# A change to a kernel

A Trainium2 kernel in Tile. Each change is traced through the code before it is run; then its result is given, and at the end why.

## The inputs

From the reference program:

~~~python
D_MODEL = 1024
BATCH = 1
SEQ = 128
DEPTH = 2
DEC_BATCH = 1
DEC_SEQ = 512
PAST_LEN = 128
GRID_W = 64
N_AH_LAYERS = (DEPTH + 1) // 2
N_ML_LAYERS = DEPTH // 2
A_HEADS = 4
A_KV_HEADS = 2
A_GROUP = A_HEADS // A_KV_HEADS
A_HEAD_DIM = 128
A_Q = A_HEADS * A_HEAD_DIM
A_KV = A_KV_HEADS * A_HEAD_DIM
Q_BLOCK = 128
ROPE_THETA = 10000.0
HY_CH = D_MODEL // 2
HY_BANDS = 8
HY_EMB = 1 + 2 * HY_BANDS
HY_W = 64
HY_TARGET = 1e-2
HY_FAST_PCT = 0.3
HY_SLOW_PCT = 1.5
HY_MAX_DECAY = math.log(HY_TARGET) / HY_FAST_PCT
HY_MIN_DECAY = math.log(HY_TARGET) / HY_SLOW_PCT
AH_IN = A_Q + 2 * A_KV + 3 * HY_CH
AH_OUT = A_Q + HY_CH
ML_HEADS = 8
ML_HEAD_DIM = D_MODEL // ML_HEADS
ML_W = ML_HEADS * ML_HEAD_DIM
ML_IN = 4 * ML_W + 4 * ML_HEADS
ML_CHUNK = 64
D_FF = 2816
NORM_EPS = 1e-6
NEG_BIG = -1e30
kernel_name = 'hybrid_diffusion_step'
~~~

The reference program's inputs, by name, type and shape:

~~~text
x_prompt: float32 [1, 128, 1024]
x_sample: float32 [1, 512, 1024]
cache_attn_k: float32 [1, 1, 128, 2, 128]
cache_attn_v: float32 [1, 1, 128, 2, 128]
state_mlstm_C: float32 [1, 1, 2, 8, 128, 128]
state_mlstm_n: float32 [1, 1, 2, 8, 128]
state_mlstm_m: float32 [1, 1, 2, 8]
c: float32 [1, 1024]
c_ctx: float32 [1024]
w_mod: float32 [2, 1024, 6144]
b_mod: float32 [2, 6144]
norm_mix_pre: float32 [2, 1024]
norm_mix_post: float32 [2, 1024]
norm_ffn_pre: float32 [2, 1024]
norm_ffn_post: float32 [2, 1024]
ffn_w_up: float32 [2, 1024, 5632]
ffn_conv_w: float32 [2, 3, 5632]
ffn_conv_b: float32 [2, 5632]
ffn_w_down: float32 [2, 2816, 1024]
ah_w_in: float32 [1, 1024, 2560]
ah_w_out: float32 [1, 1024, 1024]
attn_q_norm: float32 [1, 128]
attn_k_norm: float32 [1, 128]
hy_conv_w: float32 [1, 3, 1536]
hy_conv_b: float32 [1, 1536]
hy_w1: float32 [1, 17, 64]
hy_b1: float32 [1, 64]
hy_w2: float32 [1, 64, 64]
hy_b2: float32 [1, 64]
hy_w3: float32 [1, 64, 1024]
hy_b3: float32 [1, 1024]
hy_sin_freq: float32 [1, 2, 64]
hy_skip: float32 [1, 512]
ml_w_in: float32 [1, 1024, 4128]
ml_b_gates: float32 [1, 32]
ml_conv_w: float32 [1, 3, 2048]
ml_conv_b: float32 [1, 2048]
ml_head_norm: float32 [1, 1024]
ml_w_out: float32 [1, 1024, 1024]
~~~

## The kernel

This version passes the check below. Parts that the changes do not touch are left out, as marked.

~~~python
import math
from contextlib import ExitStack
import numpy as np
import concourse.bass as bass
import concourse.tile as tile
from concourse import mybir
from concourse._compat import with_exitstack
F32 = mybir.dt.float32
FR = mybir.dt.float32r
I32 = mybir.dt.int32
BF = mybir.dt.bfloat16
AF = mybir.ActivationFunctionType
ALU = mybir.AluOpType
AX = mybir.AxisListType
P = 128
D = 1024
KT = D // P
LS, LP = 512, 128
T = LS + LP
# ... lines 20 to 28 left out
HC = 512
HE = 17
HW = 64
# ... lines 32 to 49 left out
class Order:
# ... lines 51 to 64 left out
        self.slots = {k: [0.0] * n for k, n in self.cap.items()}
# ... lines 66 to 68 left out
        self.after = None
# ... lines 70 to 125 left out
    def side_after(self, *aps):
        self.after = self.avail(aps)
    def side_free(self, ap):
        self.after = self.last[ap.name][0]
    def spawn(self, gen, after=(), low=0.0, lead=None, urgent=False):
# ... lines 131 to 139 left out
        return t if all(k in self.ready for k in r) else None
# ... lines 141 to 176 left out
        assert w is not None, [(x[1].__name__, x[2]) for x in self.sides]
# ... lines 178 to 201 left out
    def gave(self, kind, ap):
        self.slots[kind].append(self.last[ap.name][0])
class Lane:
    def __init__(self, od, engine, key):
        self.od, self.engine, self.key = od, engine, key
    def cost(self, op, outs, ins, accum):
# ... lines 208 to 211 left out
        one = lambda a: a.free_size() == 1 and n > 1
# ... lines 213 to 253 left out
    def __init__(self, run, src=None, prep=None, hold=False, keys=(), away=False):
        self.run, self.src, self.prep, self.hold, self.keys = run, src, prep, hold, keys
# ... lines 256 to 262 left out
def hybrid_step(ctx: ExitStack, tc: tile.TileContext, A: dict, O: dict):
    od = Order()
# ... lines 265 to 270 left out
    rp = ctx.enter_context(tc.tile_pool(name="rp", bufs=11))
# ... lines 272 to 275 left out
    def const(shape, name, src=None, dt=F32):
# ... lines 277 to 280 left out
    def page(name, dt=F32):
        return pp.tile([P, 648], dt, tag="pg", name=name)
    def row(name, dt=F32):
        return rp.tile([P, D], dt, tag="row", name=name)
    def small(name, n, dt=F32):
        return sp.tile([P, 8], dt, tag="sm", name=name)[:, :n]
    def mm(name):
        t = mmp.tile([P, 1024], F32, tag="mm", name=name)
        od.got("mm", t)
        return t
    def aux(name):
        t = auxp.tile([P, 512], F32, tag="aux", name=name)
        od.got("aux", t)
        return t
    def MM(out, lhsT, rhs, start=True, stop=True):
        r = nc.tensor.matmul(out, lhsT, rhs, start=start, stop=stop)
        n = 1
        for d in rhs.shape[1:]:
            n *= d
        k = lhsT.shape[0] / P
        if rhs.dtype == FR:
            od.issue("PE", max(57.0, 0.4453 * n + 4.0), [out], [lhsT, rhs], 162.0, n / 2.4 * k)
        else:
            od.issue("PE", 2 * max(112.0, n / 1.2 + 4.0), [out], [lhsT, rhs], 165.0, n / 0.6 * k)
# ... lines 305 to 315 left out
    def V(name, i=0, n=1, p0=0, p1=P):
        o = VEC[name][0]
        return vec[p0:p1, o + i : o + i + n]
    def split(h, l, src, eng=None, copy=nc.scalar.copy):
        copy(h, src)
        (eng or nc.vector).tensor_tensor(l, src, h.bitcast(F32), op=ALU.subtract)
# ... lines 322 to 348 left out
    def fm_task(src, act, name, evac, needs=()):
# ... lines 350 to 358 left out
    def fm_head(specs, act, needs_a, needs_b):
# ... lines 360 to 372 left out
        def late(n):
            def run(w):
                m, o = n - n % 2, n % 2 * 512
                own = OWN and n == n_ - 1 and not o
                if own:
                    pl = st[m][:, 512:1024]
                else:
                    od.take("aux")
                    pl = aux(specs[n][1] + "l")
# ... lines 382 to 430 left out
    def tm_tasks(lhs, src, nk, groups, name, finish, prep=None, needs=lambda k, g: (), single=False, tail=False, own=None, stay=(), whole=False):
        out, held, away = [], {}, set()
        def cols(w, c):
# ... lines 434 to 436 left out
        def group(g, order):
            tiles, pss = groups[g], {}
# ... lines 439 to 510 left out
        for ps, c0, c1 in parts:
            nc.scalar.activation(z[:, c0:c1], ps, AF.Identity, bias=V(bname, m), scale=w(1))
        for ps, c0, c1 in parts:
# ... lines 514 to 525 left out
    def mod_shift(l, s, pt, bias):
# ... lines 527 to 530 left out
        src = m if bias else pt3
# ... lines 532 to 544 left out
        while len(early["tiles"]) < min(n, len(early["blocks"])):
            q = len(early["tiles"])
# ... lines 547 to 549 left out
            early["tiles"].append(t)
    def mod_early(l, s, whole):
# ... lines 552 to 565 left out
        def make(n, k):
            src = A["w_mod"][l, k * 256 : (k + 1) * 256, s * D + n * 512 : s * D + n * 512 + 512]
            src = src.rearrange("(j p) c -> p j c", p=P)
# ... lines 569 to 571 left out
            def run(w):
# ... lines 573 to 576 left out
                parts, c = ([early["tiles"][q]], sc) if whole else (w, scr)
# ... lines 578 to 593 left out
    def mod_section(l, s):
        def finish():
            yield
            if s not in (2, 5) and (l, s) in NOFOLD:
                yield "aux"
                pt = aux(f"modt{l}{s}")
                for k in range(KT):
                    for g in range(2):
                        MM(pt[:, 2 * k + g : 2 * k + g + 1], acc[g][:, k * P : (k + 1) * P], ones[:, 0:1])
                mod_shift(l, s, pt, True)
                return
            if s not in (2, 5):
                t, a, b = mw.tile([P, D], F32, tag="mw", name=f"modf{l}{s}"), slice(0, 64), slice(64, P)
# ... lines 607 to 611 left out
                od.side_after(t)
# ... lines 613 to 616 left out
                for k in range(KT):
                    MM(pt[:, 2 * k : 2 * k + 2], t[:, k * P : (k + 1) * P], V("half", 0, 2))
                mod_shift(l, s, pt, True)
                return
            for g in range(2):
                t = row(f"gate{l}{s}{g}")
# ... lines 623 to 625 left out
                od.side_after(low)
                for n in range(2):
                    c = slice(n * 512, n * 512 + 512)
                    yield "aux"
                    pb = aux(f"modp{l}{s}{g}{n}")
                    MM(pb, onesr, h[:, c], True, False)
                    MM(pb, onesr, low[:, c], False, True)
                    nc.vector.tensor_tensor(t[:, c], pb, gain[:, c], op=ALU.mult)
                    od.gave("aux", pb)
# ... lines 635 to 641 left out
        acc = [row(f"acc{l}{s}{g}") for g in range(2)]
        prod = None
        if (l, s) in PAGES:
            prod = [(page(f"modp{l}{s}{n}")[:, 0:512], slice(n * 512, n * 512 + 512)) for n in range(2)]
        elif (l, s) not in WHOLE:
            prod = [(row(f"modp{l}{s}"), slice(0, D))]
        if s in (2, 5):
# ... lines 649 to 652 left out
            gain = row(f"modn{l}{s}")
            src = A["post_mix" if s == 2 else "post_ffn"][l : l + 1, :]
            nc.sync.dma_start(gain, src.broadcast_to([P, D]))
        for k in range(KT):
            if k + 1 < KT:
# ... lines 658 to 660 left out
                w.append(load(k + 1))
            od.side_after(w[k])
            yield
            if k == 1 and s in (2, 5):
                for g, eng in enumerate((nc.vector, nc.gpsimd)):
# ... lines 666 to 672 left out
            else:
                nc.vector.scalar_tensor_tensor(acc[0], w[k], c[:, 0:1], acc[0], op0=ALU.mult, op1=ALU.add)
                for t, a in prod or [(w[k], slice(0, D))]:
                    nc.scalar.mul(t, w[k][:, a], c[:, 1:2])
                    nc.gpsimd.tensor_tensor(acc[1][:, a], acc[1][:, a], t, op=ALU.add)
        od.side_after(*acc)
        yield
        yield from finish()
# ... lines 681 to 686 left out
    def mod_chain(sections, keys):
        yield list(keys)
        for l, s in sections:
            yield from mod_section(l, s)
# ... lines 691 to 700 left out
    def pre_norm(xs, tiles, l, s, act, name, key, xn, pages):
        n = len(tiles)
        ss = small(name + "ss", n)
        for j, i in enumerate(tiles):
            od.side_after(xs[i])
# ... lines 706 to 709 left out
        for c in (slice(0, 512), slice(512, D)):
            for j, i in enumerate(tiles):
# ... lines 712 to 716 left out
        sh, gs = mods[l, s], mods[l, s + 1]
        t0 = tiles[0] * P
        runs = [(max(a, t0), min(b, t0 + n * P), g) for a, b, g in ((0, LS, 0), (LS, T, 1))]
        od.side_after(*[xn[i][:, 0:512] for i in tiles])
        yield
        for k in range(KT):
            yield "aux"
            ps = aux(f"{name}t{k}")
            for j, i in enumerate(tiles):
# ... lines 726 to 730 left out
            for a, b, g in runs:
                if a < b and k % 2 == 0:
                    nc.vector.tensor_scalar(y[:, a - t0 : b - t0], ps[:, a - t0 : b - t0], gs[:, k, g : g + 1],
                                            sh[:, k, g : g + 1], op0=ALU.mult, op1=ALU.add)
                elif a < b:
                    nc.scalar.activation(y[:, a - t0 : b - t0], ps[:, a - t0 : b - t0], AF.Identity,
                                         bias=sh[:, k, g : g + 1], scale=gs[:, k, g : g + 1])
            od.gave("aux", ps)
            c = slice(t0, t0 + n * P)
            split(h[:, c], low[:, c], y, nc.gpsimd if k % 2 else nc.vector,
                  nc.vector.tensor_copy if k % 2 else nc.scalar.copy)
# ... lines 742 to 745 left out
    def first_norm(xs, xT, tiles, junk):
        ss = small(f"x{tiles[0]}ss", len(tiles))
        for j, i in enumerate(tiles):
            od.side_after(xs[i])
# ... lines 750 to 753 left out
        for j, i in enumerate(tiles):
            nc.vector.tensor_scalar(xs[i], xs[i], r[:, j : j + 1], None, op0=ALU.mult)
        for i in tiles:
            od.side_after(xs[i])
# ... lines 758 to 761 left out
            for k in range(KT):
                (nc.vector.tensor_copy if i % 2 else nc.scalar.copy)(
                    xT[k][:, i * P : (i + 1) * P], ps[:, k * P : (k + 1) * P])
            od.gave("mm", ps)
            yield 0
            od.ready.add(("xT", i))
    def first_mod(xT, act):
        yield [("xT", i) for i in range(NTT)] + [("mod", 0, 0), ("mod", 0, 1)]
        sh, gs = mods[0, 0], mods[0, 1]
        act = act()
        for k in range(KT):
            y = xT[k]
            nc.vector.tensor_scalar(y[:, 0:LS], y[:, 0:LS], gs[:, k, 0:1], sh[:, k, 0:1], op0=ALU.mult, op1=ALU.add)
            nc.scalar.activation(y[:, LS:T], y[:, LS:T], AF.Identity, bias=sh[:, k, 1:2], scale=gs[:, k, 1:2])
# ... lines 776 to 783 left out
    def boundary(pss, tiles, l, s, xs, nxt, name, key, pages=None):
# ... lines 785 to 791 left out
        for j, i in enumerate(tiles):
            if nxt is not None and i >= ROWS:
                t[i] = mw.tile([P, D], F32, tag="mw", name=f"{name}t{i}")
            else:
                t[i] = row(f"{name}t{i}")
            nc.scalar.activation(junk, pss[i], AF.Square, accum_out=ss[:, j : j + 1])
            nc.vector.tensor_tensor(t[i], pss[i], mods[l, s, 0 if i < 4 else 1], op=ALU.mult)
            od.gave("mm", pss[i])
            yield 0
        od.side_after(ss)
        yield
        r = rsqrt(ss, n, 1.0 / D, name)
        for j, i in enumerate(tiles):
# ... lines 805 to 810 left out
        yield from pre_norm(xs, tiles, l + (s == 5), 3 if s == 2 else 0, nxt, name + "n", key, t, pages)
    def finish_last(pss, tiles, l, xs):
        i, j = tiles
        ss, v = small("lss", 3), small("lv", 2)
        ti, tj = row("lti"), row("ltj")
        junk = page("lj").bitcast(BF)[:, 0:D]
        yield [("mod", l, 5)]
        H = [slice(0, 512), slice(512, 1024)]
        gi, gj = (mods[l, 5, 0 if x < 4 else 1] for x in tiles)
        nc.scalar.activation(junk, pss[i], AF.Square, accum_out=ss[:, 0:1])
        nc.vector.tensor_tensor(ti, pss[i], gi, op=ALU.mult)
        for c in range(2):
            nc.scalar.activation(junk[:, H[c]], pss[j][c], AF.Square, accum_out=ss[:, c + 1 : c + 2])
            if c == 0:
                nc.vector.tensor_tensor(tj[:, H[0]], pss[j][0], gj[:, H[0]], op=ALU.mult)
# ... lines 826 to 828 left out
        for x, c in ((i, 1), (j, 0), (j, 1)):
            t, q = (ti, 0) if x == i else (tj, 1)
            if (x, c) == (j, 1):
                nc.vector.tensor_tensor(tj[:, H[1]], pss[j][1], gj[:, H[1]], op=ALU.mult)
# ... lines 833 to 841 left out
    C1 = 6.28125
    C2 = float(np.float32(np.float32(pi2 - C1) // 2.0**-22 * 2.0**-22))
    C3 = pi2 - C1 - C2
    PIB = float(np.nextafter(np.float32(np.pi), np.float32(0)))
    def sin_arg(ps, fname, bname, name):
        x = page(name + "x")[:HW, :T]
        k = page(name + "k")[:HW, :T]
        nc.vector.tensor_scalar(x, ps, V(bname, 0, 1, 0, HW), V(fname, 0, 1, 0, HW), op0=ALU.add, op1=ALU.mult)
        nc.vector.tensor_scalar(k, x, 1.0 / pi2, MAGIC, op0=ALU.mult, op1=ALU.add)
        nc.vector.tensor_scalar(k, k, MAGIC, None, op0=ALU.subtract)
        for cc in (C1, C2, C3):
            nc.vector.scalar_tensor_tensor(x, k, -cc, x, op0=ALU.mult, op1=ALU.add)
# ... lines 854 to 886 stand in the diff
        nc.gpsimd.memset(hh[1][HW:P, :T], 0.0)
        nc.gpsimd.memset(hh[1][HW : HW + 1, :T], 1.0)
        src, wt = z[:HE], w[:HE, 0:HW]
        for n, (fn, bn) in enumerate((("hf0", "hb1"), ("hf1", "hb2"))):
            yield "mm"
            ps = mm(f"hyp{n}")
            MM(ps[:HW, 0:512], wt, src[:, 0:512])
            MM(ps[:HW, 512:T], wt, src[:, 512:T])
            x = sin_arg(ps[:HW, 0:T], fn, bn, f"hys{n}")
            od.gave("mm", ps)
            od.side_after(x)
            yield
            h = hh[n]
            nc.scalar.activation(h[:HW, :T], x, AF.Sin)
            src, wt = h[:HW], w[:HW, HW : 2 * HW]
            yield
        hy["h"] = h
        od.ready.add("sin")
    hs, hd = [], []
    def filter_block(b):
        yield ["sin"]
        c = slice(0, HC)
        yield "mm"
        ps = mm(f"hyf{b}")
        for n in range(2):
            MM(ps[:, n * 512 : n * 512 + 512], hy["h"][:, block(b)], hy["w3"][:, n * 512 : n * 512 + 512])
        load_win(b + 2)
        fb = page(f"fb{b}")
        s_, d_ = page(f"hs{b}"), page(f"hd{b}")
        nc.scalar.copy(fb[:, c], ps[:, 512:1024])
        nc.vector.tensor_tensor(s_[:, c], ps[:, 0:512], fb[:, c], op=ALU.add)
        nc.vector.tensor_tensor(d_[:, c], ps[:, 0:512], fb[:, c], op=ALU.subtract)
        od.gave("mm", ps)
        nc.vector.tensor_tensor(s_[:, c], s_[:, c], hy["win"][b][:, c], op=ALU.mult)
        nc.gpsimd.tensor_tensor(d_[:, c], d_[:, c], hy["win"][b][:, c], op=ALU.mult)
        hs.append(s_)
        hd.append(d_)
    hy["win"] = {}
    def load_win(b):
# ... lines 926 to 937 stand in the diff
        ps = mm("gpp")
        for q, s_ in enumerate((hs[4], hd[4])):
            MM(ps[:, q * 512 : q * 512 + 512], hy["dfp"][:, q * P : (q + 1) * P], s_[:, 0:HC])
        nc.scalar.copy(hy["gp"], ps)
        od.gave("mm", ps)
        od.ready.add("G")
    def inline(gen):
        def run(_):
            for r in gen:
                if isinstance(r, str):
                    od.take(r)
                elif isinstance(r, list):
# ... lines 950 to 952 left out
    vx, vt, yv, mix = {}, {}, {}, {}
    def gated_value(i, z1, zv):
        vx[i] = page(f"vx{i}")
        nc.vector.tensor_tensor(vx[i][:, 0:T], z1[:, 0:T], zv[:, 0:T], op=ALU.mult)
        if not vt:
            for b in range(5):
                vt[b] = page(f"vt{b}")
        yield
        for bs in ((0, 1, 2, 3), (4,)):
            yield "aux"
            ps = aux(f"vxt{i}")
            for b in bs:
                TR(ps[:, b % 4 * P : b % 4 * P + P], vx[i][:, block(b)])
            for b in bs:
                nc.scalar.copy(vt[b][:, i * P : (i + 1) * P], ps[:, b % 4 * P : b % 4 * P + P])
            od.gave("aux", ps)
        od.ready.add(("vt", i))
    def load_idft():
# ... lines 971 to 988 stand in the diff
        ps = aux(f"iz{i}")
        for q in range(2):
            MM(ps[:, 0:P], yp[:, q * 256 + cl : q * 256 + cl + P], hy["dfp"][:, 256 + q * P : 256 + (q + 1) * P],
               q == 0, q == 1)
        nc.vector.scalar_tensor_tensor(vx[i][:, LS:T], vx[i][:, LS:T], V("hskip", i), ps[:, 0:P],
                                       op0=ALU.mult, op1=ALU.add)
        od.gave("aux", ps)
        od.ready.add(("y", i))
    def long_conv(hf):
        yield ["G", ("vt", 2 * hf), ("vt", 2 * hf + 1)]
        if hf == 0:
            load_idft()
        gp = hy["gp"]
        cols = slice(hf * 256, hf * 256 + 256)
        vp, yp = page(f"vp{hf}")[:, 0:512], page(f"yp{hf}")[:, 0:512]
        h0, h1 = slice(0, 256), slice(256, 512)
        yield "aux"
        ps = aux(f"vpp{hf}")
        for q, o in enumerate((h0, h1)):
            MM(ps[:, o], hy["dfp"][:, q * P : (q + 1) * P], vt[4][:, cols])
        nc.scalar.copy(vp, ps)
        od.gave("aux", ps)
        gr, gi = gp[:, cols], gp[:, 512 + cols.start : 512 + cols.stop]
        nc.vector.tensor_tensor(yp[:, h0], vp[:, h0], gr, op=ALU.mult)
        nc.gpsimd.tensor_tensor(yp[:, h1], vp[:, h0], gi, op=ALU.mult)
        nc.vector.tensor_tensor(vp[:, h0], vp[:, h1], gi, op=ALU.mult)
        nc.gpsimd.tensor_tensor(vp[:, h1], vp[:, h1], gr, op=ALU.mult)
# ... lines 1016 to 1045 stand in the diff
        nc.gpsimd.tensor_tensor(vx[i][:, 0:T], z[:, 0:T], vx[i][:, 0:T], op=ALU.mult)
        mix[4 + i] = vx[i]
        od.ready.add(("mix", 4 + i))
    at = {}
    def attn_setup():
        at["rope"] = page("rope")[:, 0:512].rearrange("p (i a b) -> p i a b", i=4, a=2)
        nc.sync.dma_start(at["rope"], A["rope"])
        at["qkg"] = row("qkg")[:, 0:768].rearrange("p (a b) -> p a b", a=6)
        nc.sync.dma_start(at["qkg"], A["qk_gain"])
        at["T"] = [page(f"qkT{h}") for h in range(NH + 2)]
        at["kc"] = const([P, 2 * P], "kc", A["cache_kT"])
        at["vv"] = [page(f"vv{i}") for i in range(3)]
        at["v"] = [at["vv"][i // 2][:, (i % 2) * 256 : (i % 2) * 256 + 256] for i in range(6)]
        nc.sync.dma_start(at["v"][5], A["cache_v"])
    def qkv_evac(ps, i):
        nc.scalar.copy(at["v"][i], ps[:, 768:1024])
        six = lambda x: x.rearrange("p (a b) -> p a b", a=6)
        yield [("mod", 0, 3 + EARLY)] + [("qk", j) for j in range(i - 1)]
        sq = row(f"qsq{i}")
# ... lines 1065 to 1072 left out
        od.gave("mm", ps)
# ... lines 1074 to 1077 left out
        else:
# ... lines 1079 to 1091 left out
            nc.vector.tensor_tensor(x1, x1, t, op=ALU.subtract)
            nc.vector.tensor_tensor(x2, x2, u, op=ALU.add)
        yield
        tk = slice(i * P, (i + 1) * P)
        for g in range(2):
# ... lines 1097 to 1100 left out
            for a in range(3):
                nc.scalar.copy(at["T"][3 * g + a][:, tk], pt[:, a * P : (a + 1) * P])
            od.gave("aux", pt)
# ... lines 1104 to 1106 left out
    def scores(kv, i, a):
        h, nm = 2 * kv + a, f"{2 * kv + a}{i}"
        tk = slice(i * P, (i + 1) * P)
        nk = 5 if i < 4 else 1
        ps = mm(f"s{nm}")
        q, k = at["T"][h][:, tk], at["T"][NH + kv]
        if i < 4:
            MM(ps[:, 0:512], q, k[:, 0:LS])
            MM(ps[:, 512:640], q, at["kc"][:, kv * P : (kv + 1) * P])
        else:
            MM(ps[:, 0:P], q, k[:, LS:T])
# ... lines 1118 to 1123 left out
        od.gave("mm", ps)
        return p, su, rr
    def attend():
# ... lines 1127 to 1129 left out
        def transposed(u, p):
# ... lines 1131 to 1136 left out
            nc.scalar.copy(pth[u][:, 0 : nk * P], pt[:, 0 : nk * P])
            od.gave("mm", pt)
        def values(u):
            kv, i, a = u
            nk = 5 if i < 4 else 1
            h, tk = 2 * kv + a, slice(i * P, (i + 1) * P)
            po = aux(f"po{kv}{i}{a}")
            for b in range(nk):
                v = at["v"][(b if b < 4 else 5) if i < 4 else 4]
                MM(po[:, 0:P], v[:, kv * P : (kv + 1) * P], pth[u][:, b * P : (b + 1) * P], b == 0, b == nk - 1)
# ... lines 1147 to 1149 left out
            nc.scalar.copy(mix[h][:, tk], po[:, 0:P])
            od.gave("aux", po)
# ... lines 1152 to 1170 left out
        for n, u in enumerate(units):
# ... lines 1172 to 1195 left out
    def up_specs(l, act, hid):
# ... lines 1197 to 1214 left out
        for j in range(NJ):
            specs.append((A["w_up"][l, j], f"g{l}{j}", gate(j)))
            specs.append((A["w_up"][l, NJ + j], f"u{l}{j}", value(j)))
        return specs
    NPRE, PREH = 5, 5
    def ffn(l, act, nxt, xs):
# ... lines 1221 to 1230 left out
        for t in tm_tasks(
# ... lines 1232 to 1236 left out
                prep=prep, tail=l == 1):
# ... lines 1238 to 1248 left out
    R = 40
# ... lines 1250 to 1252 left out
    def gates(parts):
        gi, gf = page("gi")[:R, :T], page("gf")[:R, :T]
        for pg, c0, c1 in parts:
            nc.scalar.activation(gi[:, c0:c1], pg[0:R], AF.Identity, bias=V("gb", 0, 1, 0, R))
            nc.scalar.activation(gf[:, c0:c1], pg[64 : 64 + R], AF.Identity, bias=V("gb", 0, 1, 64, 64 + R))
        od.spawn(gate_chain(gi, gf))
    def gate_chain(gi, gf):
# ... lines 1260 to 1265 left out
        mp, dm, ws = small("mp", 5)[:R], small("dm", 5)[:R], small("ws", 5)[:R]
# ... lines 1267 to 1272 left out
        nc.vector.scalar_tensor_tensor(lf, gf, 0.0, t1, op0=ALU.min, op1=ALU.subtract)
        f8, b8 = slice(0, 8), slice(32, 40)
        for rows, d in ((f8, lambda ap: ap), (b8, lambda ap: ap[:, ::-1])):
            nc.vector.tensor_tensor_scan(d(b_[rows]), d(cm[rows]), d(lf[rows]), 0.0, ALU.mult, ALU.add)
            nc.vector.tensor_tensor_scan(d(m_[rows, 0:LS]), d(lf[rows, 0:LS]), d(gi[rows, 0:LS]),
                                         V("m0", 0, 1, rows.start, rows.stop), ALU.add, ALU.max)
            nc.vector.tensor_tensor_scan(d(m_[rows, LS:T]), d(lf[rows, LS:T]), d(gi[rows, LS:T]), 0.0,
# ... lines 1280 to 1282 left out
        nc.sync.dma_start(O["new_m"][8:16, :], m_[32:40, LS : LS + 1])
        nc.vector.tensor_copy(mp[f8, 0:1], V("m0", 0, 1, 0, 8))
        nc.vector.tensor_copy(mp[f8, 1:4], m_[f8, 127:384:128])
        nc.vector.tensor_copy(mp[b8, 3:4], V("m0", 0, 1, 32, 40))
        nc.vector.tensor_copy(mp[b8, 0:3], m_[b8, 128:385:128])
        nc.vector.tensor_tensor(dm[f8], b_[f8, 127:640:128], m_[f8, 127:640:128], op=ALU.subtract)
        nc.vector.tensor_tensor(dm[b8], b_[b8, 0:513:128], m_[b8, 0:513:128], op=ALU.subtract)
        nc.vector.tensor_tensor(ws, dm, mp, op=ALU.add)
        ng, aa = page("negM")[:R, :T], page("aa")[:R, :T]
        nc.vector.tensor_tensor(ng, b_, m_, op=ALU.subtract)
        nc.vector.tensor_tensor(aa, gi, b_, op=ALU.subtract)
# ... lines 1294 to 1328 left out
        ps = aux("wsp")
# ... lines 1330 to 1390 left out
    def direction(h, d, q, v1, kw, ssb, cb, hs, co):
# ... lines 1392 to 1399 left out
        for c in range(5):
            s = slice(c * P, (c + 1) * P)
            nc.vector.scalar_tensor_tensor(w[:, s], mb[:, s], col[:, c, 0, g : g + 1], msk[:, d, :],
                                           op0=ALU.add, op1=ALU.add)
        od.gave("mm", mb)
# ... lines 1405 to 1407 left out
        od.side_after(kw, v1)
        yield "aux"
        pd = aux(f"dl{nm}")
        for n in range(3):
            c = seq[n]
            MM(pd[:, n * 129 : n * 129 + 129], kw[:, c * P : (c + 1) * P], v1[:, c, :])
# ... lines 1414 to 1417 left out
        od.gave("aux", pd)
        od.side_after(cb)
        yield "mm"
        nu = page(f"nu{nm}")[:, 0:645].rearrange("p (c e) -> p c e", c=5)
        ps = mm(f"it{nm}")
        t4 = ps.rearrange("p (c e) -> p c e", c=4)
        for c in range(4):
            MM(t4[:, c, 0:129], q[:, c * P : (c + 1) * P], cb[:, c, :])
        nc.vector.tensor_tensor(nu[:, 0:4, :], t4[:, :, 0:129],
                                bc(col[:, 0:4, 1, g].unsqueeze(2), [P, 4, 129]), op=ALU.mult)
        od.gave("mm", ps)
        od.side_after(w)
        yield "aux"
        pin = aux(f"pi{nm}")
        MM(pin[:, 0:129], w[:, LS:T], v1[:, 4, :])
        nc.scalar.copy(nu[:, 4, :], pin[:, 0:129])
        od.gave("aux", pin)
        yield "mm"
        ps = mm(f"in{nm}")
        i4 = ps.rearrange("p (c e) -> p c e", c=4)
        for c in range(4):
            MM(i4[:, c, 0:129], w[:, c * P : (c + 1) * P], v1[:, c, :])
        nc.vector.tensor_tensor(nu[:, 0:4, :], nu[:, 0:4, :], i4[:, :, 0:129], op=ALU.add)
        od.gave("mm", ps)
# ... lines 1442 to 1446 left out
        if ("hd", h) not in od.ready:
            nc.vector.tensor_tensor(c5(hs[:, 0:T]), nu[:, :, 0:P], bc(dn.unsqueeze(2), [P, 5, P]), op=ALU.mult)
            od.ready.add(("hd", h))
        else:
            for c in range(5):
                s = slice(c * P, (c + 1) * P)
                nc.vector.scalar_tensor_tensor(hs[:, s], nu[:, c, 0:P], dn[:, c : c + 1], hs[:, s],
                                               op0=ALU.mult, op1=ALU.add)
            od.ready.add(("hs", h))
        yield "aux"
        pc = aux(f"pc{nm}")
        MM(pc[:, 0:P], v1[:, 4, 0:P], kw[:, LS:T])
        MM(pc[:, P : P + 1], kw[:, LS:T], v1[:, 4, P : P + 1])
        nc.scalar.copy(co[:, d * P : d * P + P], pc[:, 0:P])
        nc.sync.dma_start(O["new_C"][d, h], co[:, d * P : d * P + P])
        nc.vector.tensor_copy(ml["n"][:, 8 * d + h : 8 * d + h + 1], pc[:, P : P + 1])
        od.gave("aux", pc)
        od.ready.add(("pc", h, d))
    def head_mix(h):
# ... lines 1466 to 1471 left out
        od.side_after(k)
        yield "mm"
        ps = mm(f"kT{h}")
# ... lines 1475 to 1477 left out
        for d in range(2):
# ... lines 1479 to 1481 left out
            kw.append(t)
        od.gave("mm", ps)
        od.side_after(q)
        yield "mm"
        ps = mm(f"ST{h}")
        for c in range(5):
            s = slice(c * P, (c + 1) * P)
            MM(ps[:, s], k[:, s], q[:, s])
        ssb = page(f"ss{h}")
        nc.scalar.activation(ssb[:, 0:T], ps[:, 0:T], AF.Copy, scale=0.25 * kscale)
        od.gave("mm", ps)
        hs, co = page(f"hs{h}"), page(f"co{h}")
        for d in range(2):
            od.spawn(direction(h, d, q, v1, kw[d], ssb, cb[d], hs, co), lead=DLEAD)
        yield [("hs", h)]
        ss = small(f"hss{h}", 5)
        for c in range(5):
            s = slice(c * P, (c + 1) * P)
            nc.scalar.activation(co[:, 2 * P : 3 * P], hs[:, s], AF.Square, accum_out=ss[:, c : c + 1])
        yield
        r = rsqrt(ss, 5, 1.0 / DH, f"hn{h}")
        nc.vector.tensor_tensor(c5(hs[:, 0:T]), c5(hs[:, 0:T]), bc(r.unsqueeze(2), [P, 5, P]), op=ALU.mult)
# ... lines 1504 to 1506 left out
        ps = mm(f"hT{h}")
        for c in range(5):
            TR(ps[:, c * P : (c + 1) * P], hs[:, c * P : (c + 1) * P])
        nc.vector.scalar_tensor_tensor(o[:, 0:T], ps[:, 0:T], V("mnorm", h), o[:, 0:T], op0=ALU.mult, op1=ALU.mult)
        od.gave("mm", ps)
# ... lines 1512 to 1516 left out
    fs = [inline(filter_block(b)) for b in range(5)] + [inline(filter_spectrum(ft)) for ft in range(3)]
# ... lines 1518 to 1530 left out
    def hyena_rest():
        for hf in range(2):
            yield from long_conv(hf)
# ... lines 1534 to 1546 left out
    tasks.append(spawn_mods(SLACK0, *[(0, 3), (0, 4)][: 1 + EARLY], keys=k0 + k1))
# ... lines 1548 to 1562 left out
    def load_x(_):
        od.need([("mod", 0, 3), ("mod", 0, 4)] + [("qk", i) for i in range(NTT)])
        for i in range(NTT):
            xs[i] = row(f"x{i}")
            nc.sync.dma_start(xs[i], A["x"][i * P : (i + 1) * P, :])
        yield
    tasks.append(Task(load_x))
    act1 = Lazy("a1")
    tasks += out_proj(mix, "w_out0", [4, 5, 6, 7, 0, 1, 2, 3], 0, act1, xs, HALVES, "o0")
    act2 = Lazy("a2")
    tasks.append(spawn_mods(SLACK2, (1, 0), (1, 1), (0, 5), (1, 3), (1, 4), keys=[("hid", 0, J0)]))
# ... lines 1574 to 1578 left out
    tasks.append(Task(consts1))
# ... lines 1580 to 1588 left out
    ts += [fm_task(src, act2, n, f) for src, n, f in hsp[PREH:]]
    ts += [fm_task(src, act2, n, f, [("hs", h - 2)] if 1 < h < NMH else ()) for h, (src, n, f) in hu]
# ... lines 1591 to 1593 left out
    tasks += out_proj(mix1, "w_out1", list(range(8)), 1, act3, xs, HALVES, "o1")
# ... lines 1595 to 1598 left out
    tasks.append(Task(fin_n))
    tasks.append(spawn_mods(SLACK4, (1, 5), keys=[("hid", 1, J1)]))
    tasks += ffn(1, act3, None, xs)
    wt_tasks = [t for t in tasks if t.src is not None]
# ... lines 1603 to 1605 left out
    def issue(n):
        while state["dma"] < min(n, len(wt_tasks)):
            t = wt_tasks[state["dma"]]
            t.raw = rw.tile([P, 1024], F32, tag="raw", name=f"wr{state['dma']}")
            three = len(t.src.shape) == 3
            if state["dma"] >= 3:
                od.dma = max(od.dma, od.last[wt_tasks[state["dma"] - 3].raw.name][0])
            nc.sync.dma_start(t.raw.rearrange("p (j c) -> p j c", j=2) if three else t.raw, t.src)
# ... lines 1614 to 1639 left out
            done = True
            if ahead > NEXT:
                return done
        return done
    def release(away=False):
        state["live"] -= not away
        issue(state["split"] + state["raws"])
        prefetch()
    state["cur"] = -1
    od.idle = lambda: prefetch(9)
    def load_x0(tiles):
        for i in tiles:
# ... lines 1652 to 1658 stand in the diff
    nc.sync.dma_start(hy["w"][:HW, HW : 2 * HW], A["hy_w2"])
    early_load(2)
    for f in early["bias"]:
        f()
    load_x0(HALVES[0])
    early_load(4)
    load_x0(HALVES[1])
    early_load(6)
    nc.sync.dma_start(hy["w3"], A["hy_w3"])
    load_win(0)
    early_load(8)
# ... lines 1670 to 1676 stand in the diff
    od.spawn(filters())
    od.spawn(first_norm(xa, xT, range(NTT), junk), [xa[0]])
    od.spawn(first_mod(xT, act0))
    for t in tasks:
        if t.src is not None:
            state["cur"] = wt_tasks.index(t)
        prefetch(0)
        for n, _ in enumerate(t.run(t.w)):
            if n == 0:
                prefetch()
            od.pump()
        if t.src is not None and not t.hold:
            release()
    od.drain()
def _consts():
    f64 = np.float64
    out = {"ident": np.eye(P, dtype=np.float32)}
# ... lines 1694 to 1710 stand in the diff
    c_, s_ = parts(256, t, t)
    out["dft_p"] = np.concatenate([c_.T, s_.T], 1)
    out["idft_p"] = np.concatenate([c_, s_], 1)
    zs, ws = [], []
    mx, mn = math.log(1e-2) / 0.3, math.log(1e-2) / 1.5
    deltas = np.abs(np.linspace(mn, mx, HC, dtype=np.float32)).astype(f64)
    for L in (LS, LP):
        tt = np.linspace(0.0, 1.0, L, dtype=np.float32)
        bands = np.arange(1, 9, dtype=np.float32)
        ang = (np.float32(2.0 * np.pi) * tt[:, None]).astype(np.float32) * bands
        ang = ang.astype(np.float32).astype(f64)
        zs.append(np.concatenate([tt[:, None], np.cos(ang), np.sin(ang)], -1).T)
        ws.append(np.exp(-tt.astype(f64)[:, None] * deltas))
# ... lines 1724 to 1731 stand in the diff
    colp = np.tile(np.arange(64), LS // 64).astype(np.float32)
    inv = (np.float32(10000.0) ** (-np.arange(32, dtype=np.float32) / np.float32(32))).astype(np.float32)
    ang = np.concatenate([row[:, None] * inv, colp[:, None] * inv], -1).astype(np.float32).astype(f64)
    rope = np.stack([np.cos(ang), np.sin(ang)], 1)
    out["rope"] = rope.reshape(4, P, 2, 64).transpose(1, 0, 2, 3)
    cm = np.ones((40, T))
    cm[:8, ::P] = 0.0
    cm[32:, P - 1 :: P] = 0.0
    out["cmask"] = cm
    i = np.arange(P)
    tm = np.zeros((P, 2, P))
    tm[:, 0, :] = np.where(i[:, None] <= i[None, :], 0.0, NEG)
# ... lines 1744 to 1746 left out
def _layout(i):
    f = np.float32
    A = _consts()
    A["x"] = np.concatenate([i["x_sample"][0], i["x_prompt"][0]], 0)
    def tiles(w):
        k, m = w.shape
        return np.ascontiguousarray(w.reshape(k // P, P, m // P, P).transpose(2, 1, 0, 3)).reshape(m // P, P, k)
    def cols(v):
        return v.reshape(-1, P).T
# ... lines 1756 to 1765 left out
    gate = np.zeros((D, P), f)
    gb = np.zeros((P, 1), f)
    for q in range(4):
        gate[:, 32 * q : 32 * q + 8] = ml[:, 4 * D + 8 * q : 4 * D + 8 * q + 8]
        gb[32 * q : 32 * q + 8, 0] = i["ml_b_gates"][0][8 * q : 8 * q + 8]
    A["w_gate"] = tiles(gate)[0]
    A["hy_w1"], A["hy_w2"] = i["hy_w1"][0], i["hy_w2"][0]
    A["hy_w3"] = np.concatenate([i["hy_w3"][0], i["hy_b3"], np.zeros((P - HW - 1, D), f)], 0)
    A["qk_gain"] = np.broadcast_to(
        np.stack([i["attn_q_norm"][0]] * 4 + [i["attn_k_norm"][0]] * 2)[None], (P, 6, P))
    A["cache_kT"] = i["cache_attn_k"][0, 0].transpose(2, 1, 0).reshape(P, 256)
    A["cache_v"] = i["cache_attn_v"][0, 0].reshape(P, 256)
    C0 = np.zeros((2, 8, P, 129), f)
# ... lines 1779 to 1781 left out
    vec = np.zeros((P, NV), f)
    def put(name, a):
        vec[: a.shape[0], VEC[name][0] : VEC[name][1]] = a
    for l in range(2):
        put(f"g_mix{l}", cols(i["norm_mix_pre"][l]))
        put(f"g_ffn{l}", cols(i["norm_ffn_pre"][l]))
        put(f"fw{l}", cols(i["ffn_conv_w"][l].reshape(-1)))
        put(f"fb{l}", cols(i["ffn_conv_b"][l]))
    put("hw", cols(i["hy_conv_w"][0].reshape(-1)))
    put("hb", cols(i["hy_conv_b"][0]))
    put("hskip", cols(i["hy_skip"][0]))
    put("mw", cols(i["ml_conv_w"][0].reshape(-1)))
    put("mb", cols(i["ml_conv_b"][0]))
    put("mnorm", cols(i["ml_head_norm"][0]))
    put("gb", gb)
    m0 = np.zeros((40, 1), f)
    m0[0:8, 0], m0[32:40, 0] = i["state_mlstm_m"][0, 0, 0], i["state_mlstm_m"][0, 0, 1]
    put("m0", m0)
    put("c", np.stack([cols(i["c"][0]), cols(i["c_ctx"])], 2).reshape(P, 16))
# ... lines 1801 to 1804 left out
    ids = np.zeros((P, 40), f)
# ... lines 1806 to 1808 left out
    comb = np.zeros((5, 4), f)
# ... lines 1810 to 1813 left out
    put("half", np.repeat(np.eye(2, dtype=f), P // 2, 0))
    for l in range(2):
        put(f"bm{l}", cols(i["b_mod"][l]))
# ... lines 1817 to 1822 left out
def kernel(**inputs):
    import concourse.bacc as bacc
    from concourse.bass_utils import run_bass_kernel_spmd
    arrays = _layout({k: np.asarray(v) for k, v in inputs.items()})
    nc = bacc.Bacc("TRN2", target_bir_lowering=False, num_devices=1)
    A = {k: nc.dram_tensor(f"in_{k}", a.shape, mybir.dt.from_np(a.dtype), kind="ExternalInput").ap()
# ... lines 1829 to 1834 left out
    return (
        y[LS:].reshape(1, LP, D),
        y[:LS].reshape(1, LS, D),
        r["out_new_k"].reshape(1, 1, LP, 2, DH),
        r["out_new_v"].reshape(1, 1, LP, 2, DH),
        r["out_new_C"].reshape(1, 1, 2, NMH, DH, DH),
        np.ascontiguousarray(r["out_new_n"].T).reshape(1, 1, 2, NMH, DH),
        r["out_new_m"].reshape(1, 1, 2, NMH),
    )
~~~

## The check

Each version is built for the chip and then run in the instruction-level simulator with its race detector on. The run must end, and the outputs must be finite and agree with the reference within bounds. A version can fail by a data race, a semaphore race, a deadlock, NaN or inf, wrong values, a read of memory that it has not written, or a refusal by the build. The simulator fills memory that was never written with NaN and refuses most reads of bytes that still belong to an earlier tile. Tile gives a tile its slot at its first write; tiles of one tag take their slots in the order in which the code first writes them, while other ready work may be reordered; a deadlock over slots is found when the kernel is built.

## Change 1, to the kernel above

~~~diff
--- before.py
+++ after.py
@@ -854,33 +854,38 @@
         nc.vector.tensor_scalar(x, x, PIB, -PIB, op0=ALU.min, op1=ALU.max)
         return x
     def block(b):
-        if b == 4:
-            return slice(LS, T)
-        t0 = (b // 2) + 2 * P * (b % 2)
-        return slice(t0, t0 + 2 * P - 1, 2)
+        return slice(LS, T) if b == 4 else slice(b, LS, 4)
     hy = {}
-    def forward(ft, src_c, src_s, cols, C, S, name):
-        n = cols.stop - cols.start
-        for comp, src, dst in ((0, src_c, C), (1, src_s, S)):
-            one = n <= 256
-            yield "aux" if one else "mm"
-            ps = (aux if one else mm)(f"{name}f{comp}")
-            w = 256 if one else 512
-            for par in range(2):
-                for q in range(2):
-                    o = (par * 2 + comp) * 256 + ft * P
-                    MM(ps[:, par * w : par * w + n], hy["dft"][q][:, o : o + P],
-                       src[par * 2 + q][:, cols], q == 0, q == 1)
+    def forward(src, cols, out, name):
+        a, b = slice(0, 256), slice(256, 512)
+        sums, diff = [], []
+        for comp in range(2):
+            t = page(f"{name}t{comp}")[:, 0:512]
+            for n in (2, 0):
+                yield "aux"
+                ps = aux(f"{name}f{comp}{n}")
+                for q, c in enumerate((a, b)):
+                    o = ((n + q) * 2 + comp) * P
+                    MM(ps[:, c], hy["dft"][:, o : o + P], src[comp][n + q][:, cols])
+                if n:
+                    nc.scalar.copy(t, ps)
+                else:
+                    u = page(f"{name}u{comp}")[:, 0:512]
+                    nc.vector.tensor_tensor(u, ps, t, op=ALU.add)
+                    nc.vector.tensor_tensor(t, ps, t, op=ALU.subtract)
+                od.gave("aux", ps)
+            sums.append(u)
+            diff.append(t)
             yield
-            t = page(f"{name}o{comp}")[:, 0:n]
-            nc.scalar.copy(t, ps[:, w : w + n])
-            nc.vector.tensor_tensor(dst[:, 0:n], ps[:, 0:n], t, op=ALU.add)
-            if comp == 0:
-                nc.vector.tensor_tensor(dst[:, n : 2 * n], ps[:, 0:n], t, op=ALU.subtract)
-            else:
-                nc.vector.scalar_tensor_tensor(dst[:, n : 2 * n], ps[:, 0:n], -1.0, t, op0=ALU.mult, op1=ALU.add)
-            od.gave("aux" if one else "mm", ps)
-            yield
+        (c, s), (dc, ds) = sums, diff
+        for o, x, y, op in ((out[0][:, a], c[:, a], c[:, b], ALU.add), (out[0][:, b], c[:, a], c[:, b], ALU.subtract),
+                            (out[1][:, a], s[:, a], s[:, b], ALU.add), (out[1][:, b], s[:, b], s[:, a], ALU.subtract),
+                            (out[2][:, a], dc[:, a], ds[:, b], ALU.add),
+                            (out[2][:, b], dc[:, a], ds[:, b], ALU.subtract),
+                            (out[3][:, a], dc[:, b], ds[:, a], ALU.subtract),
+                            (out[3][:, b], dc[:, b], ds[:, a], ALU.add)):
+            nc.vector.tensor_tensor(o, x, y, op=op)
+        yield
     def filters():
         z, w = hy["z"], hy["w"]
         hh = [page(f"hyh{n}") for n in range(2)]
@@ -926,12 +931,33 @@
         if b < 5:
             hy["win"][b] = page(f"win{b}")
             nc.sync.dma_start(hy["win"][b][:, 0:HC], A["hy_win"][b])
-    G = []
-    def filter_spectrum(ft):
-        if ft < 2:
-            gc, gs = row(f"gc{ft}"), row(f"gs{ft}")
-            yield from forward(ft, hs, hd, slice(0, HC), gc, gs, f"g{ft}")
-            G.append((gc, gs))
+    G = {}
+    def filter_spectrum(n):
+        if n < 2:
+            w = 512
+            for comp, src in enumerate((hs, hd)):
+                yield "mm"
+                ps = mm(f"g{n}f{comp}")
+                for par in range(2):
+                    for q in range(2):
+                        b = 2 * q + par
+                        o = (b * 2 + comp) * P
+                        MM(ps[:, par * w : par * w + w], hy["dfg"][n][:, o : o + P], src[b][:, 0:HC], q == 0, q == 1)
+                yield
+                t = page(f"g{n}o{comp}")[:, 0:HC]
+                g = row(f"g{n}{'cs'[comp]}")
+                two = g.rearrange("p (h a c) -> p h a c", h=2, a=2)
+                half = lambda x: x.rearrange("p (h c) -> p h c", h=2)
+                nc.scalar.copy(t, ps[:, w : 2 * w])
+                nc.vector.tensor_tensor(two[:, :, 0], half(ps[:, 0:w]), half(t), op=ALU.add)
+                if comp == 0:
+                    nc.vector.tensor_tensor(two[:, :, 1], half(ps[:, 0:w]), half(t), op=ALU.subtract)
+                else:
+                    nc.vector.tensor_tensor(two[:, :, 1], half(t), half(ps[:, 0:w]), op=ALU.subtract)
+                od.gave("mm", ps)
+                for hf in range(2):
+                    G[hf, n, comp] = g[:, hf * 512 : hf * 512 + 512]
+                yield
             return
         hy["gp"] = row("gp")
         yield "mm"
@@ -971,18 +997,16 @@
         hy["dfi"] = row("dfi")
         nc.sync.dma_start(hy["dfi"], A["idft_s"])
         nc.sync.dma_start(hy["dfp"][:, 256:512], A["idft_p"])
-    def inverse(i, ab, yp):
+    def inverse(i, uv, yp):
         cl = (i % 2) * P
         ps = aux(f"iy{i}")
-        for par in range(2):
-            for n, (ft, comp) in enumerate(((0, 0), (0, 1), (1, 0), (1, 1))):
-                o = ((2 if par else 2 * ft) + comp) * 256
-                MM(ps[:, par * 256 : par * 256 + 256],
-                   ab[par * 2 + comp][:, ft * 256 + cl : ft * 256 + cl + P],
-                   (hy["dft"][ft] if par else hy["dfi"])[:, o : o + 256], n == 0, n == 3)
-        yield
-        ys = vx[i][:, 0:LS].rearrange("p (t a) -> p t a", a=2)
-        nc.vector.scalar_tensor_tensor(ys, ys, V("hskip", i), ps.rearrange("p (a t) -> p t a", a=2),
+        for b in range(4):
+            for comp in range(2):
+                MM(ps[:, b * P : b * P + P], uv[b][:, comp * 256 + cl : comp * 256 + cl + P],
+                   hy["dfi"][:, (b * 2 + comp) * P : (b * 2 + comp) * P + P], comp == 0, comp == 1)
+        yield
+        ys = vx[i][:, 0:LS].rearrange("p (t a) -> p t a", a=4)
+        nc.vector.scalar_tensor_tensor(ys, ys, V("hskip", i), ps.rearrange("p (a t) -> p t a", a=4),
                                        op0=ALU.mult, op1=ALU.add)
         od.gave("aux", ps)
         yield "aux"
@@ -1016,30 +1040,37 @@
         nc.vector.tensor_tensor(yp[:, h0], yp[:, h0], vp[:, h0], op=ALU.subtract)
         nc.vector.tensor_tensor(yp[:, h1], yp[:, h1], vp[:, h1], op=ALU.add)
         yield
-        ab = [page(f"ab{hf}{q}")[:, 0:512] for q in range(4)]
-        for ft in range(2):
-            C, S = page(f"vc{ft}{hf}")[:, 0:512], page(f"vs{ft}{hf}")[:, 0:512]
-            yield from forward(ft, vt, vt, cols, C, S, f"v{ft}{hf}")
-            two = lambda x: x.rearrange("p (a b) -> p a b", a=2)
-            gc, gs = (two(x)[:, :, cols] for x in G[ft])
-            m1, m2 = page(f"m1{ft}{hf}")[:, 0:512], page(f"m2{ft}{hf}")[:, 0:512]
-            nc.vector.tensor_tensor(two(m1), two(C), gc, op=ALU.mult)
-            nc.gpsimd.tensor_tensor(two(m2), two(S), gs, op=ALU.mult)
-            nc.vector.tensor_tensor(two(C), two(C), gs, op=ALU.mult)
-            nc.gpsimd.tensor_tensor(two(S), two(S), gc, op=ALU.mult)
-            nc.vector.tensor_tensor(m1, m1, m2, op=ALU.subtract)
+        cs = [page(f"vf{hf}{n}")[:, 0:512] for n in range(4)]
+        yield from forward((vt, vt), cols, cs, f"v{hf}")
+        x, z = ([page(f"v{n}{q}{hf}")[:, 0:512] for q in range(2)] for n in "xz")
+        sd = []
+        for n in range(2):
+            (C, S), (gc, gs) = cs[2 * n : 2 * n + 2], (G[hf, n, c] for c in range(2))
+            nc.vector.tensor_tensor(x[0], C, gc, op=ALU.mult)
+            nc.gpsimd.tensor_tensor(x[1], S, gs, op=ALU.mult)
+            nc.vector.tensor_tensor(C, C, gs, op=ALU.mult)
+            nc.gpsimd.tensor_tensor(S, S, gc, op=ALU.mult)
+            nc.vector.tensor_tensor(x[0], x[0], x[1], op=ALU.subtract)
             nc.vector.tensor_tensor(C, C, S, op=ALU.add)
+            pl, mi = page(f"vp{n}{hf}")[:, 0:512], page(f"vm{n}{hf}")[:, 0:512]
             a, b = slice(0, 256), slice(256, 512)
-            o = slice(ft * 256, ft * 256 + 256)
-            nc.vector.tensor_tensor(ab[0][:, o], m1[:, a], m1[:, b], op=ALU.add)
-            nc.vector.tensor_tensor(ab[2][:, o], m1[:, a], m1[:, b], op=ALU.subtract)
-            nc.vector.tensor_tensor(ab[1][:, o], C[:, a], C[:, b], op=ALU.subtract)
-            nc.vector.tensor_tensor(ab[3][:, o], C[:, a], C[:, b], op=ALU.add)
+            nc.vector.tensor_tensor(pl[:, a], x[0][:, a], x[0][:, b], op=ALU.add)
+            nc.vector.tensor_tensor(pl[:, b], C[:, b if n else a], C[:, a if n else b], op=ALU.subtract)
+            nc.vector.tensor_tensor(mi[:, b if n else a], x[0][:, a], x[0][:, b], op=ALU.subtract)
+            nc.vector.tensor_tensor(mi[:, a if n else b], C[:, a], C[:, b], op=ALU.add)
+            sd.append((pl, mi))
             yield
+        (p0, m0), (p1, m1) = sd
+        uv = [x[0], z[0], x[1], z[1]]
+        nc.vector.tensor_tensor(uv[0], p0, p1, op=ALU.add)
+        nc.vector.tensor_tensor(uv[2], p0, p1, op=ALU.subtract)
+        nc.vector.tensor_tensor(uv[1], m0, m1, op=ALU.add)
+        nc.vector.tensor_tensor(uv[3], m0, m1, op=ALU.subtract)
+        od.side_after(*uv)
         yield
         for i in (2 * hf, 2 * hf + 1):
             yield "aux"
-            yield from inverse(i, ab, yp)
+            yield from inverse(i, uv, yp)
             yield
     def hy_out(i, z):
         yield [("y", i)]
@@ -1652,7 +1683,8 @@
             nc.sync.dma_start(xa[i], A["x"][i * P : (i + 1) * P, :])
     xa = [row(f"xa{i}") for i in range(NTT)]
     hy["z"], hy["w"], hy["w3"] = page("hyz"), page("hyw"), row("hyw3")
-    hy["dft"] = [row(f"dft{q}") for q in range(2)]
+    hy["dfg"] = [row(f"dft{q}") for q in range(2)]
+    hy["dft"] = hy["dfg"][0]
     hy["dfp"] = page("dftp")
     nc.sync.dma_start(hy["z"][:HE, :T], A["hy_z"])
     nc.sync.dma_start(hy["w"][:HE, 0:HW], A["hy_w1"])
@@ -1670,7 +1702,7 @@
     issue(3)
     load_win(1)
     for q in range(2):
-        nc.sync.dma_start(hy["dft"][q], A["dft_s"][q])
+        nc.sync.dma_start(hy["dfg"][q], A["dft_s"][q])
     nc.sync.dma_start(hy["dfp"][:, 0:256], A["dft_p"])
     xT = [page(f"xT{k}") for k in range(KT)]
     junk = page("xj").bitcast(BF)[:, 0:D]
@@ -1694,17 +1726,15 @@
     def parts(n, t, f, sc=1.0):
         a = 2.0 * np.pi * (f[:, None] + 0.5) * t[None, :] / n
         return np.cos(a) * sc, np.sin(a) * sc
-    f = np.arange(256, dtype=f64)
-    p = np.arange(256, dtype=f64)
-    s = np.zeros((2, P, 4, 256))
-    iv = np.zeros((P, 2, 2, 256))
-    for par in range(2):
-        c_, s_ = parts(1024, 2 * p + par, f)
-        for comp, m in enumerate((c_, s_)):
-            for q in range(2):
-                s[q, :, par * 2 + comp, :] = m[:, q * P : (q + 1) * P].T
-                if par == 0:
-                    iv[:, q, comp, :] = m[q * P : (q + 1) * P, :]
+    f = np.arange(P, dtype=f64)
+    s = np.zeros((2, P, 4, 2, P))
+    iv = np.zeros((P, 4, 2, P))
+    for b in range(4):
+        for comp, m in enumerate(parts(1024, 4 * f + b, f)):
+            s[0, :, b, comp, :] = m.T
+            iv[:, b, comp, :] = m
+        for comp, m in enumerate(parts(1024, 4 * f + b, 255 - f)):
+            s[1, :, b, comp, :] = m.T
     out["dft_s"] = s.reshape(2, P, 1024)
     out["idft_s"] = iv.reshape(P, 1024)
     t = np.arange(P, dtype=f64)
@@ -1724,8 +1754,7 @@
     out["hy_z"] = np.concatenate(zs, 1)
     win = np.zeros((5, P, HC))
     for b in range(4):
-        t0 = (b // 2) + 2 * P * (b % 2)
-        win[b] = ws[0][t0 : t0 + 2 * P : 2] / 512.0
+        win[b] = ws[0][b::4] / 512.0
     win[4] = ws[1] / 128.0
     out["hy_win"] = win
     row = np.repeat(np.arange(LS // 64), 64).astype(np.float32)
~~~

### Trace

1. The hunks in order.
 - `block(b)` becomes `slice(b, LS, 4)`; `forward` now uses four single-bank `aux` tiles per half, pages `t`/`u`, and eight combining adds and subtracts.
 - `filter_spectrum` writes four rows `g` and fills the dict `G[hf, n, comp]`, with `mm` PSUM.
 - `inverse` runs eight 128-column matmuls into one `aux` bank from `uv` and `hy["dfi"]`.
 - `long_conv` has new pages `vf`, `vx../vz..`, `vp..`, `vm..`.
 - `hy["dfg"]` holds two rows, and `hy["dft"]` names the first; the DMA target is renamed.
 - `_consts` rebuilds `dft_s`, `idft_s` and `hy_win`.

2. Blocks. Does `slice(b, LS, 4)` give 128 columns for every b? b=0: 0..508. b=1: 1..509, (512-1)/4 rounded up is 128. b=3: 3..511, 128. Rounding up is what the code needs elsewhere: `m_[f8, 127:384:128]` fills three columns of `mp[f8, 1:4]`. The filter uses `hy["h"][:, block(b)]` as lhsT, so partition p of `hs[b]` is time 4p+b. The window is `ws[0][b::4]`, the same times. `vt[b]` comes from transposes of `vx[i][:, block(b)]`, also 4p+b. All three agree.

3. Tables. `s.reshape(2, P, 1024)` with axes (b, comp, f) puts block b, component comp at column (2b+comp)*128. `forward` reads `o = ((n + q) * 2 + comp) * P`, `filter_spectrum` `(b * 2 + comp) * P`, and `inverse` the same form on `dfi`. Orientation: `m` is [f, t]; `m.T` puts time on partitions for the forward lhsT, and `iv` keeps f on partitions for the inverse rhs. Last column: b=3, comp=1 gives 896..1023, inside the 1024-column row.

4. Forward algebra. Write c_b, s_b for the block sums at frequency f. The pass n=2 leaves t=[x2,x3]; n=0 gives u=[x0+x2, x1+x3] and then t=[x0-x2, x1-x3]. The second op reads and writes `t` at equal addresses, after `u` has read it. Frequency 511-f has cos times (-1)^t and sin times -(-1)^t: C=c0+c2-(c1+c3), S=s1+s3-(s0+s2). `out[0]` and `out[1]` match, including `s[:, b], s[:, a]`. At 255-f the angle is pi*b/2 minus the old one: cos by block is c, s, -c, -s and sin is -s, c, s, -c. So C=c0-c2+s1-s3, which is `dc[a]+ds[b]`; S=c1-c3-(s0-s2), which is `dc[b]-ds[a]`. Its partner 256+f has C=c0-c2-(s1-s3) and S=c1-c3+(s0-s2). `out[2]` and `out[3]` match in both halves.

5. Filter spectrum. For n=1 the matrix is `dfg[1]`, at 255-f directly. par=0 sums blocks 0 and 2, par=1 blocks 1 and 3. The row view "p (h a c)" with h=2, a=2, c=256 is 1024 columns; `two[:, :, 0]`, `half(ps)` and `half(t)` are all [128,2,256]. Slot a=1 is even minus odd for cos and odd minus even for sin, as step 4 needs. `g[:, hf*512 : +512]` is thus [freq, partner] for channels hf*256 onward, the layout of `cs`.

6. Product and inverse. A = C*gc - S*gs lands in `x[0]`, B = C*gs + S*gc in `C`; `S*gc` in place follows the read of S by `x[1]`, and Tile orders across engines. Even times need A_a+A_b on cos and B_a-B_b on sin; odd times A_a-A_b and B_a+B_b. n=0 gives `pl`=[A+, B_a-B_b], `mi`=[A-, B+]. For n=1, converting back to f: b=0 needs cos A+, sin B_b-B_a; b=1 cos B+, sin A-; b=2 and b=3 their negatives. The code for n=1 gives `pl[b]`=C[b]-C[a], `mi[b]`=A-, `mi[a]`=B+. Hence uv[0]=p0+p1, uv[2]=p0-p1, uv[1]=m0+m1, uv[3]=m0-m1 all agree, with the list order [x0, z0, x1, z1].

7. Is `x[0]` overwritten while wanted? In trip n=1 it is rewritten after `pl`/`mi` of trip 0 read it. `uv[0]` overwrites it after trip 1's `mi`; z is first written by `uv[1]` and `uv[3]`. Every page has its writer before any reader. `cs` pages are each filled in both halves before use.

8. PSUM. In `inverse` each of four column groups opens and closes before the next: b=0 columns 0..127, last 384..511, one 2 KiB bank. A later `start` clears the bank's bits but not data, as the Trainium skill's PSUM page states, and no closed group accumulates again. `forward`'s two matmuls per tile are single ones. `filter_spectrum` places par 0 and 1 in separate banks of a 1024-column `mm`. GpSimd operands (`x[1]`, S, G) are SBUF. The read `ps.rearrange("p (a t) -> p t a", a=4)` is [128,128,4], equal to `ys`, so column b*128+p meets time 4p+b.

9. Slots. The page pool's size is left out, so compare peaks in `long_conv`. Before, ft=1: four `ab`, yp, C, S, m1, m2 are nine. Now after `forward`: yp, two t, four cs are seven; in trip 1: C, x0, x1, p0, m0, p1, m1, yp are eight. Four `u`/`t` with yp and two cs are seven. No rise. Rows: four g as before, dft0, dft1, dfi; `dfg[1]` now dies at the filter spectrum instead of the last inverse. Does a moved emission order starve a slot elsewhere? `Order` is partly left out; nothing printed shows that.

10. Protocol. `forward` takes "aux" before each `aux()` and gives it back after its last reader; no second tile is held in between. `filter_spectrum` yields "mm" and None, which `inline` handles, and "G" is still added by its n=2 call. `od.side_after(*uv)` takes written slices, as `od.side_after(*[xn[i][:, 0:512] ...])` does. Page names such as "vx00" and "vp00" differ from "vx0" and "vp0". Uses of `hy["dft"]` in the printed code are only `forward`, and row dft0 is loaded by DMA under `dfg[0]`, the same tile.

11. Weighing. No fault was found. The riskiest new piece is the folding of n=1 into `uv`; it closes on `pl[:, b]` and `mi[:, b if n else a]` matching the quarter-turn signs. The remaining risk is a shifted emission order against an unseen pool size. The forecast is that the version passes.

Verdict before the run: it passes the check (chance of passing: 86 in 100).

### Result

The version passed the check.

## Why change 1 passed

A near version deadlocked:

~~~text
DeadlockException: Deadlock detected!
Tile qkg_1260 (needed by I-1261, InstDMACopy from kernel.py::230) is waiting for a slot of tag 'row' of pool 'rp' (bufs=11); all of that tag's slots are held by acc040_1224, acc041_1225, dfi_1008, dft_108, ga0_458, ga1_491, gb0_459, gb1_492, gp_524, vf00_1176, vf01_1177.
If the tiles on a line above must be live at the same time, raise bufs= for their tag or give some of them another tag.
  line 1836, in kernel: with tile.TileContext(nc) as tc:
~~~

From that version to this one (the hunks that bear on the fault; 4 others are left out):

~~~diff
--- before.py
+++ after.py
@@ -857,34 +857,33 @@
         return slice(LS, T) if b == 4 else slice(b, LS, 4)
     hy = {}
-    def forward(src_c, src_s, cols, out, name):
-        dft = hy["dft"]
-        w = 256
-        sums, tail = row(f"{name}a"), row(f"{name}t")
-        pss = []
-        for n in range(2):
-            yield "mm"
-            ps = mm(f"{name}f{n}")
-            for q in range(4):
-                b, comp = 2 * (1 - n) + q % 2, q // 2
-                o = (b * 2 + comp) * P
-                MM(ps[:, q * w : q * w + w], dft[:, o : o + P], (src_s if comp else src_c)[b][:, cols])
-            pss.append(ps)
-            if n == 0:
-                nc.scalar.copy(tail, ps)
-                od.gave("mm", ps)
-        yield
-        ps = pss[1]
-        nc.vector.tensor_tensor(sums, ps, tail, op=ALU.add)
-        nc.vector.tensor_tensor(tail, ps, tail, op=ALU.subtract)
-        od.gave("mm", ps)
-        q4 = lambda x: x.rearrange("p (a b) -> p a b", a=4)
-        s4, d4 = q4(sums), q4(tail)
-        o0, o1 = q4(out[0]), q4(out[1])
-        nc.vector.tensor_tensor(o0[:, 0::2], s4[:, 0::2], s4[:, 1::2], op=ALU.add)
-        nc.vector.tensor_tensor(o0[:, 1], s4[:, 0], s4[:, 1], op=ALU.subtract)
-        nc.vector.tensor_tensor(o0[:, 3], s4[:, 3], s4[:, 2], op=ALU.subtract)
-        nc.vector.tensor_tensor(o1[:, 0], d4[:, 0], d4[:, 3], op=ALU.add)
-        nc.vector.tensor_tensor(o1[:, 3], d4[:, 1], d4[:, 2], op=ALU.add)
-        nc.vector.tensor_tensor(o1[:, 1:3], d4[:, 0:2], d4[:, 3:1:-1], op=ALU.subtract)
+    def forward(src, cols, out, name):
+        a, b = slice(0, 256), slice(256, 512)
+        sums, diff = [], []
+        for comp in range(2):
+            t = page(f"{name}t{comp}")[:, 0:512]
+            for n in (2, 0):
+                yield "aux"
+                ps = aux(f"{name}f{comp}{n}")
+                for q, c in enumerate((a, b)):
+                    o = ((n + q) * 2 + comp) * P
+                    MM(ps[:, c], hy["dft"][:, o : o + P], src[comp][n + q][:, cols])
+                if n:
+                    nc.scalar.copy(t, ps)
+                else:
+                    u = page(f"{name}u{comp}")[:, 0:512]
+                    nc.vector.tensor_tensor(u, ps, t, op=ALU.add)
+                    nc.vector.tensor_tensor(t, ps, t, op=ALU.subtract)
+                od.gave("aux", ps)
+            sums.append(u)
+            diff.append(t)
+            yield
+        (c, s), (dc, ds) = sums, diff
+        for o, x, y, op in ((out[0][:, a], c[:, a], c[:, b], ALU.add), (out[0][:, b], c[:, a], c[:, b], ALU.subtract),
+                            (out[1][:, a], s[:, a], s[:, b], ALU.add), (out[1][:, b], s[:, b], s[:, a], ALU.subtract),
+                            (out[2][:, a], dc[:, a], ds[:, b], ALU.add),
+                            (out[2][:, b], dc[:, a], ds[:, b], ALU.subtract),
+                            (out[3][:, a], dc[:, b], ds[:, a], ALU.subtract),
+                            (out[3][:, b], dc[:, b], ds[:, a], ALU.add)):
+            nc.vector.tensor_tensor(o, x, y, op=op)
         yield
     def filters():
@@ -1020,11 +1041,10 @@
         nc.vector.tensor_tensor(yp[:, h1], yp[:, h1], vp[:, h1], op=ALU.add)
         yield
-        cs = [row(f"vf{hf}{n}") for n in range(2)]
-        yield from forward(vt, vt, cols, cs, f"v{hf}")
+        cs = [page(f"vf{hf}{n}")[:, 0:512] for n in range(4)]
+        yield from forward((vt, vt), cols, cs, f"v{hf}")
         x, z = ([page(f"v{n}{q}{hf}")[:, 0:512] for q in range(2)] for n in "xz")
         sd = []
         for n in range(2):
-            C, S = cs[n][:, 0:512], cs[n][:, 512:1024]
-            gc, gs = G[hf][n][:, 0:512], G[hf][n][:, 512:1024]
+            (C, S), (gc, gs) = cs[2 * n : 2 * n + 2], (G[hf, n, c] for c in range(2))
             nc.vector.tensor_tensor(x[0], C, gc, op=ALU.mult)
             nc.gpsimd.tensor_tensor(x[1], S, gs, op=ALU.mult)
~~~

The place most easily broken was the row pool, `bufs=11`. The code's rule is that same-tag tiles share those slots, so live rows must leave one for `qkg`. The near version's message lists eleven holders: `acc040`, `acc041`, `dfi`, `dft`, `ga0`, `ga1`, `gb0`, `gb1`, `gp`, `vf00`, `vf01`. The DMA that first writes `qkg` found no slot.

The deciding line is `cs = [page(f"vf{hf}{n}")[:, 0:512] for n in range(4)]`, which moves the spectra out of the row tag. The new `forward` likewise keeps `t` and `u` in pages, where the near one took two rows, `sums` and `tail`.

At the comparable point the rows are two accumulators, `dfi`, `dft0`, four `g` rows and `gp`: nine, and ten with `qkg`. `dft1` is last read in `filter_spectrum(1)`; even counted, the total is eleven. The kernel before the change reached eleven there too: its `inverse` still read `hy["dft"][ft]`, so both `dft` rows stayed live.

Which waits close the near version's cycle is not printed. Likely the reads that would free `vf00` and `vf01` stood behind the write of `qkg`.

The trace in hindsight. The forecast was right. Steps 4 to 7 decided the values: the quarter-turn signs, the `pl`/`mi` order and the reuse of `x[0]` recount correctly.

Step 9 came nearest to the real risk, noting "four g as before" and that `dfg[1]` dies earlier. It left out `gp`, the accumulators and `qkg`, and never set the sum against the printed `bufs=11`; nine rows plus `qkg` is ten. Its page peaks, nine before and eight after, recount correctly.

Its doubt about emission order rested on left-out lines of `Order` and an unseen page-pool size. The pass settles that doubt for this build; behaviour on a chip is not run.

To carry over. When a change moves buffers between pool tags or alters how long they live, list the live tiles of each tag at its fullest point, the next tile to be written included, and compare with the printed `bufs`.
